# A change to a kernel

A Trainium2 kernel in Tile. Each change is traced through the code before it is run; then its result is given, and at the end why.

## The inputs

From the reference program:

~~~python
D_MODEL = 1024
BATCH = 1
SEQ = 1024
DEPTH = 2
HEAD_DIM = 64
N_RWKV_HEADS = 8
D_RWKV = N_RWKV_HEADS * HEAD_DIM
N_DIFF_HEADS = 4
D_DIFF = N_DIFF_HEADS * 2 * HEAD_DIM
DECAY_LORA = 64
AAA_LORA = 64
GATE_LORA = 128
RWKV_COLS = 3 * D_RWKV + DECAY_LORA + AAA_LORA + GATE_LORA
AB_COLS = RWKV_COLS + 3 * D_DIFF
RWKV_GN_EPS = 64e-5
ROPE_THETA = 500000.0
ROPE_DIM = HEAD_DIM // 4
Q_BLOCK = 128
CHUNK = 128
GMLP_GROUPS = 8
D_GMLP = D_MODEL
D_FF = 2816
CONV_W = 3
N_AB = (DEPTH + 1) // 2
N_C = DEPTH // 2
DEEPNORM_ALPHA = (2 * DEPTH) ** 0.25
DEEPNORM_BETA = (8 * DEPTH) ** -0.25
kernel_name = 'hybrid_rwkv7_diffattn_gmlp_convffn'
~~~

The reference program's inputs, by name, type and shape:

~~~text
x: float32 [1, 1024, 1024]
ab_w_in: float32 [1, 1024, 3328]
ab_shift_mu: float32 [1, 1792]
ab_w0: float32 [1, 512]
ab_w2: float32 [1, 64, 512]
ab_a0: float32 [1, 512]
ab_a2: float32 [1, 64, 512]
ab_g2: float32 [1, 128, 512]
ab_k_k: float32 [1, 512]
ab_k_a: float32 [1, 512]
ab_r_k: float32 [1, 8, 64]
ab_lnx_g: float32 [1, 512]
ab_lnx_b: float32 [1, 512]
ab_lam_q1: float32 [1, 64]
ab_lam_k1: float32 [1, 64]
ab_lam_q2: float32 [1, 64]
ab_lam_k2: float32 [1, 64]
ab_subln_g: float32 [1, 128]
ab_w_out: float32 [1, 1024, 1024]
c_w_in: float32 [1, 1024, 2048]
c_b_in: float32 [1, 2048]
c_ln_g: float32 [1, 1024]
c_ln_b: float32 [1, 1024]
c_w_s: float32 [1, 8, 128, 128]
c_b_s: float32 [1, 8, 128]
c_w_out: float32 [1, 1024, 1024]
ln1_g: float32 [2, 1024]
ln1_b: float32 [2, 1024]
ffn_w_up: float32 [2, 1024, 5632]
ffn_conv_w: float32 [2, 3, 2816]
ffn_conv_b: float32 [2, 2816]
ffn_w_down: float32 [2, 2816, 1024]
ln2_g: float32 [2, 1024]
ln2_b: float32 [2, 1024]
~~~

## The kernel

This version passes the check below. Parts that the changes do not touch are left out, as marked.

~~~python
import math
from contextlib import ExitStack, nullcontext
from itertools import chain, islice
import numpy as np
import concourse.bass as bass
import concourse.tile as tile
from concourse import mybir
PD = [2, 4, 6]
NSTD = int("3")
ROLL = (NSTD + 1) // 2
SQP = [1, 4]
CH = [2, 2, 2, 2, 2, 1]
CHL = int("3")
LP = [0, 3, 4]
PA = [999, 999, 999]
NE = int("5")
LNA = [0, 1, 2, 3, 4, 5, 6, 7]
LNV = [3, 5, 7]
AQ = [0]
AQC = [5]
WLO = "".split(",")
IDV = [9]
WLD = "-,A22,-,-,-,S1+S2".split(",")
DL = int("5")
MN = int("0")
LE = int("1")
FP = int("1")
HA = int("0")
LOV = "T1,T4"
LOG = "T1,T2,B22"
GRES = int("4")
# ... lines 32 to 34 left out
AF = mybir.ActivationFunctionType
ALU = mybir.AluOpType
PSUM = bass.MemoryType.PSUM
DRAM = bass.MemoryType.DRAM
P = 128
D = 1024
S = 1024
KT = D // P
HW = 512
NH = S // HW
FF = 2816
NFT = FF // P
NBANK = dict(zip(("pj", "sc", "at", "ch"), [2, 2, 2, 2]))
ALPHA = 4 ** 0.25
class Ring:
    def __init__(self, tiles):
        self.tiles, self.i = list(tiles), -1
    def __call__(self):
        self.i = (self.i + 1) % len(self.tiles)
        return self.tiles[self.i]
def cut(ts):
    return [t[:, i:i + HW] for t in ts for i in range(0, S, HW)]
class Builder:
    def __init__(self, tc, ctx, a):
# ... lines 59 to 62 left out
        self.const = ent(tc.tile_pool(name="const", bufs=1))
        self.wp = ent(tc.tile_pool(name="wp", bufs=2))
        self.xp = ent(tc.tile_pool(name="xp", bufs=1))
        self.dram = ent(tc.tile_pool(name="dram", bufs=1, space=DRAM))
        c = self.const
        ones = c.tile([P, 1], F32, name="onesD")
        nc.gpsimd.memset(ones, 1.0 / D)
        self.onesD = ones.broadcast_to([P, P])
        self.ident = c.tile([P, P], F32, name="ident")
        self.mhalf = c.tile([P, 8], F32, name="mhalf")
# ... lines 73 to 76 left out
    def xtile(self, i, dt=F32R):
        return self.xp.tile([P, HW], dt, tag=f"x{i}", bufs=2 * KT, name=self.uid("x"))
    def xtiles(self, i):
        return [(self.xtile(i), self.xtile(i)) for k in range(KT)]
    def xhl(self, xa, h):
        return xa[0] if h == 0 else [None] * 4 + xa[1][4:]
    def rsqrt(self, t):
        m = self.mhalf
        if len(t.shape) == 3:
            m = m.rearrange("p (a b) -> p a b", a=t.shape[1])
        else:
            m = m[:, :t.shape[1]]
        self.nc.gpsimd.tensor_tensor(out=t, in0=t, in1=m, op=ALU.pow)
    def turn(self, tag, n):
        self.turns[tag] = (self.turns.get(tag, -1) + 1) % n
        return f"{tag}{self.turns[tag]}"
    def again(self, src, tag, bufs=1, n=None, size=HW):
        return [src.tile([P, size], F32, tag=tag, bufs=bufs, name=self.uid(tag)) for i in range(n or bufs)]
    def gs_some(self):
        return cut([self.again(self.rw, t, size=S)[0] for t in ("LT00", "LT10", "MB0", "BK1")])
    def uid(self, s):
        self.n += 1
        return f"{s}{self.n}"
    def cload(self, name, shape, src=None, pool=None):
        t = (pool or self.const).tile(shape, F32, name=f"c_{name}")
        self.nc.sync.dma_start(t, self.a[name] if src is None else src)
        return t
    def split(self, src, hi, lo, eng=None):
        nc = self.nc
        nc.scalar.copy(hi, src)
        (eng or nc.gpsimd).tensor_tensor(out=lo, in0=src, in1=hi.bitcast(F32), op=ALU.subtract)
    def load_w(self, src, n=1024, extra=False):
        wp = self.wp
        raw = wp.tile([P, 1024], F32, tag="wraw", bufs=2, name=self.uid("wraw"))
# ... lines 111 to 116 left out
        else:
            hi, lo = [wp.tile([P, 1024], F32R, tag=t, bufs=3, name=self.uid(t)) for t in ("whi", "wlo")]
        self.split(raw[:, :n], hi[:, :n], lo[:, :n], self.weng)
        return hi, lo
    def mm3(self, ps, w, x, first, last, **kw):
        mm = self.nc.tensor.matmul
        (wh, wl), (xh, xl) = w, x
        mm(ps, wl, xh, start=first, stop=False, **kw)
        mm(ps, wh, xl, start=False, stop=False, **kw)
        self.last = mm(ps, wh, xh, start=False, stop=last, **kw).ins
    def gemm(self, *args):
        for _ in self.gemm_it(*args):
            pass
    def gemm_it(self, ps, w, xs, n, ks=None, first=True, last=True):
        ks = ks or range(n)
        for i, k in enumerate(ks):
            self.mm3(ps, (w[0][:, k * P:(k + 1) * P], w[1][:, k * P:(k + 1) * P]), xs[k], first and i == 0,
                     last and i == len(ks) - 1)
            yield
    class LN:
        pass
    def ln_new(self, c=slice(0, HW)):
        s = Builder.LN()
        s.eng, s.banks, s.side = self.nc.vector, None, None
        s.s1 = self.s1[:, c]
        s.n, s.c, s.w = 0, c, c.stop - c.start
        return s
    def ln_acc(self, s, z):
        if s.n == 0:
            s.z0 = z
        elif s.n == 1:
            s.eng.tensor_tensor(out=s.s1, in0=s.z0, in1=z, op=ALU.add)
        else:
            s.eng.tensor_tensor(out=s.s1, in0=s.s1, in1=z, op=ALU.add)
        s.n += 1
    def ln_finish(self, s, z, g, b, xhl=None, out=None):
        self.ln_apply(s, z, self.ln_stats(s, z), g, b, xhl, out)
    def ln_stats(self, s, z):
# ... lines 155 to 179 left out
        rt = self.const.tile([P, 4], F32, tag="rt", bufs=2, name=self.uid("lnrt"))[:, :nt]
# ... lines 181 to 213 left out
    def ffn(self, layer, xa, xd, lng, lnb, out=None, xout=None):
        nc, a, rw = self.nc, self.a, self.rw
        vec, act, pool, sync = nc.vector, nc.scalar, nc.gpsimd, nc.sync
        wup, wdq = a["w_up"][layer], a["w_dq"][layer]
        cw = self.const.tile([P, NFT, 4], F32, tag="cw", name=f"cw{layer}")
        sync.dma_start(cw, a["conv"][layer])
        gd = [self.dram.tile([P, S], F32, name=f"gd{layer}_{f}") for f in range(NFT)]
# ... lines 221 to 230 left out
        def operand(src, tiles, eng=None):
            hl = [tiles.pop(0) for _ in range(2)]
            self.split(src, *hl, eng)
            return hl
        sums = Ring([z[0][k] for k in (2, 6, 3, 7)])
        W = {f: {} for f in range(NFT)}
# ... lines 237 to 253 left out
        def gated(f, G):
            c = conv()
            vec.tensor_scalar(out=c, in0=G[:, 0:HW], scalar1=cw[:, f, 0:1], scalar2=cw[:, f, 3:4], op0=ALU.mult, op1=ALU.add)
            for j in (1, 2):
                vec.scalar_tensor_tensor(out=c, in0=G[:, j:j + HW], scalar=cw[:, f, j:j + 1], in1=c, op0=ALU.mult, op1=ALU.add)
            act.activation(c, c, AF.Silu)
            return c
        def store(f, h, c, v, eng=vec):
            eng.tensor_tensor(out=c, in0=c, in1=v, op=ALU.mult)
            sync.dma_start(gd[f][:, h * HW:(h + 1) * HW], c)
        norms = dict(zip(PA, (self.ln_mean, self.ln_var, self.ln_rs)))
        order = [0, None]
        def after(h=0):
            if h:
                return nullcontext()
            order[1] = norms.get(order[0], order[1])
            order[0] += 1
            return self.tc.issue_after(order[1]) if order[1] else nullcontext()
        def std(f, h):
            for _ in load_up(f, ("A11", "A12", "A21", "A22")):
                pass
            G = self.gate()
            for i, names in enumerate((("A11", "A12"), ("A21", "A22"))):
# ... lines 277 to 281 left out
                if i == 0:
                    act.copy(G[:, 2:], ps)
                    if h == 0:
                        pool.memset(G[:, 0:2], 0.0)
                        tails[f] = self.const.tile([P, 2], F32, tag="tail", bufs=NSTD, name=self.uid("tail"))
# ... lines 287 to 295 left out
        X = {"B11": xa[0][:4], "B21": xa[0][4:], "B22": xa[1][4:], "T1": [], "T2": [], "T3": [], "T4": []}
        def second(n, k, tiles):
            z11, z21, z12, z22 = z[0][k], z[0][k + 4], z[1][k], z[1][k + 4]
            o, x, y = {"T1": (z11, z12, z11), "T2": (z11, z22, z11), "T3": (z22, z22, z12), "T4": (z21, z21, z11)}[n]
            vec.tensor_tensor(out=o, in0=x, in1=y, op=ALU.subtract)
            X[n].append(operand(o, tiles, vec if n in LOV else pool))
# ... lines 302 to 304 left out
        def again(*tags):
            ts = f32r(sum([new(t) if t[0] in "LM" else self.again(rw, t) for t in tags], []))
            brief.extend(ts)
            return ts
# ... lines 309 to 314 left out
            def b12(k):
                self.split(z[1][k], *xa[1][k], vec if k in LNV else pool)
# ... lines 317 to 326 left out
        def prod(bank, f, n, x, first=False, after=nullcontext):
            while n not in W[f]:
                next(build)
            w = W[f].pop(n)
            for k in range(4):
                with after():
                    self.mm3(bank, [u[:, k * P:(k + 1) * P] for u in w], X[x][k], first and k == 0, k == 3, skip_group_check=True)
            wt.extend(w)
            if len(wt) > 1:
                next(build, None)
# ... lines 337 to 345 left out
        for i, f in enumerate(early):
# ... lines 347 to 351 left out
            ge[f] = self.dram.tile([P, HW], F32, name=f"ge{layer}_{f}")
# ... lines 353 to 395 left out
        NP = NFT // 2
# ... lines 397 to 402 left out
        G = {i: {} for i in range(NP)}
# ... lines 404 to 422 left out
        WQ = {(ci, q): {} for ci in range(len(chunks)) for q in range(4)}
# ... lines 424 to 432 left out
            def op(names, src, b):
                t = wt if len(wt) > 1 else gt
                hl = [t.pop(0) for _ in range(2)]
                self.split(src, *[v(u, b) for u in hl], vec if names[0] in WLD[ci] else pool)
                for i, n in enumerate(names):
                    WQ[ci, q][n] = hl, [[u[:, (j * b + i) * P:(j * b + i + 1) * P] for u in hl] for j in range(m)]
# ... lines 439 to 468 left out
        def acc(i, j, q, bank, first=False, c=slice(0, HW), ci=None):
            y = z[j][q + 4 * i][:, c]
            if j and ci in AQC and i in AQ:
                t = spare()
                act.copy(t, bank)
                pool.tensor_tensor(out=y, in0=y, in1=t, op=ALU.add)
            elif first:
                vec.scalar_tensor_tensor(out=y, in0=y, scalar=ALPHA, in1=bank, op0=ALU.mult, op1=ALU.add)
            else:
                vec.tensor_tensor(out=y, in0=y, in1=bank, op=ALU.add)
# ... lines 479 to 498 left out
        def p7():
            t = w7.pop(0)
            w4.append(t)
            oc, oq, A_ = t
            pd(A_, oc, oq, "S3", "T3", free=True)
            acc(1, 1, oq, A_, ci=oc)
        def p4():
            oc, oq, A_ = w4.pop(0)
            pd(A_, oc, oq, "A22", "T4", free=True)
            acc(1, 0, oq, A_, oc == 0)
        def p2():
            b, end = hold[q], ci == len(chunks) - 1
            pd(b, ci, q, "A12", "B21", ci == 0, True, end)
            if end:
                acc(0, 0, q, b)
        def p6():
            pd(A, ci, q, "S2", "T2")
            acc(0, 1, q, A, ci == 0, ci=ci)
            w7.append((ci, q, A))
        for ci, q in [(ci, q) for ci in range(len(chunks)) for q in range(4)]:
            if (ci, q) == (DL, 0):
                ra = Ring([rc(), rc(), ra(), ra()])
            A = ra()
# ... lines 522 to 551 left out
        def norm(h, c, s, zc):
            if out is None:
                xn.append(self.xtiles(h))
            fin.append((s, zc, self.ln_stats(s, zc), lng, lnb, xn[h] if xn else None, [o[:, c] for o in (xout or out)[h]]))
        def ln_new(c=slice(0, HW)):
            s = self.ln_new(c)
            if out is not None:
                s.eng = pool
                s.side = self.xtile(0, F32)[:, c]
            return s
# ... lines 562 to 595 left out
    def gmlp(self, xa, xd, lng, lnb, xout):
        nc, a = self.nc, self.a
        xn = []
        NT = HW // P
# ... lines 600 to 605 left out
        bu = gp.tile([P, KT], F32, name="bu")
        nc.sync.dma_start(bu, a["c_bu"])
        gb = gp.tile([P, 2, KT], F32, name="gb")
# ... lines 609 to 613 left out
        bd = gp.tile([P, KT], F32, name="bd")
# ... lines 615 to 625 left out
        for h in range(NH):
            vs = self.gs_some()
            v = [vs[2 * t:2 * t + 2] for t in range(NT)]
            st = [gp.tile([P, 2, 6], F32, tag="st", bufs=4, name=self.uid("st")) for t in range(NT)]
# ... lines 630 to 643 left out
            for t in range(NT):
                mv = gp.tile([P, 2], F32, tag="mv", bufs=2, name=self.uid("mv"))
                nc.vector.bn_aggr(out=mv, in_=st[t])
                rs = gp.tile([P, 1], F32, tag="rsv", bufs=2, name=self.uid("rsv"))
# ... lines 648 to 675 left out
    def out_proj(self, *args):
        for _ in self.out_proj_it(*args):
            pass
        return args[4]
    def out_proj_it(self, wo, ys, xd, z, s, parts=(range(KT),)):
        nc, vec = self.nc, self.nc.vector
        for i, ks in enumerate(parts):
            few = len(ks) < 3 and [self.load_w(wo[:, :, k * P:(k + 1) * P].rearrange("d p c -> p d c")) for k in ks]
            for d in range(KT):
                if i == 0:
                    nc.sync.dma_start(z[d], xd[d])
                w, pd = few or self.load_w(wo[d]), self.up()
                for j, k in enumerate(ks):
                    wk, c = (w[j], d) if few else (w, k)
                    self.mm3(pd, [u[:, c * P:(c + 1) * P] for u in wk], ys[k], j == 0, j == len(ks) - 1)
                    yield
                if i == 0:
                    vec.scalar_tensor_tensor(out=z[d], in0=z[d], scalar=ALPHA, in1=pd, op0=ALU.mult, op1=ALU.add)
                else:
                    vec.tensor_tensor(out=z[d], in0=z[d], in1=pd, op=ALU.add)
                if i == len(parts) - 1:
                    self.ln_acc(s, z[d])
C = 64
NC = HW // C
CDEC = math.exp(-0.5)
VF=[int(x) for x in "0,0,0,0".split(",")]
EN = "11010111,00001111,11111111,01111111,00010001,00000000,00000000".split(",")
TURNS = {"LT0": 3, "LT1": 3, "MB": 3, "BK": 2, "Z": 2, "Y": 2}
class Rwkv:
    def __init__(self, B, pool, ps):
        self.B, self.nc, self.pool, self.ps = B, B.nc, pool, ps
        nc = B.nc
        self.dq = nc.sync
        self.ident = B.ident
        self.last = pool.tile([P, 14], F32, name="lastc")
        nc.gpsimd.memset(self.last, 0.0)
        self.st = [pool.tile([P, C], F32, name=f"st{p}") for p in range(4)]
        for t in self.st:
            nc.gpsimd.memset(t, 0.0)
    def consts(self):
        B, pool = self.B, self.pool
        nc, a = B.nc, B.a
        self.mu = B.cload("mu", [P, 14], pool=pool)
        self.vec = B.cload("rvec", [P, 4, 7], pool=pool)
        for i in (0, 1, 3):
            nc.gpsimd.tensor_scalar(out=self.vec[:, :, i], in0=self.vec[:, :, i], scalar1=0.5, scalar2=None, op0=ALU.mult)
        self.mask = B.cload("cmask", [P, 3, C], pool=pool)
        self.rst = B.cload("rst", [P, P], a["rst"].broadcast_to([P, P]), pool=pool)
        self.bones = B.cload("bones", [P, P], pool=pool)
        self.low = B.cload("low", [P, 32], pool=pool)
    def t(self, tag, bufs=1, shape=(P, HW), dt=F32):
        if tag in TURNS:
            tag, bufs = self.B.turn(tag, TURNS[tag]), 1
        return self.pool.tile(list(shape), dt, tag=tag, bufs=bufs, name=self.B.uid(tag))
    def project(self, f, xa, w=None):
        nc, B = self.nc, self.B
        ps = self.ps.tile([P, HW], F32, tag="pj", bufs=NBANK["pj"], name=B.uid("pj"))
        yield from B.gemm_it(ps, w or B.load_w(B.a["w_rwkv"][f]), xa, KT)
        pr = self.t("pr", 2, (P, HW + 2))[:, 1:]
        nc.scalar.copy(pr[:, 1:], ps)
        nc.gpsimd.tensor_copy(pr[:, 0:1], self.last[:, f:f + 1])
        nc.gpsimd.tensor_copy(self.last[:, f:f + 1], pr[:, HW:])
        return pr
    def shift(self, f, pr, out, eng=None):
        nc = self.nc
        (eng or nc.gpsimd).tensor_tensor(out=out, in0=pr[:, :HW], in1=pr[:, 1:], op=ALU.subtract)
        nc.vector.scalar_tensor_tensor(out=out, in0=out, scalar=self.mu[:, f:f + 1], in1=pr[:, 1:], op0=ALU.mult, op1=ALU.add)
# ... lines 743 to 755 left out
    def lowrank(self, i, lw, xl, rows, tag="pj"):
        B = self.B
        ps = self.ps.tile([P, HW], F32, tag=tag, bufs=NBANK[tag], name=B.uid("pl"))
        B.nc.tensor.matmul(ps, lw[rows], xl[i][rows], start=True, stop=True)
        return ps
    def unit(self, h, p, xs, out):
# ... lines 762 to 764 left out
        O = [slice(0, 64), slice(64, 128)]
        T = [O[1], O[0]]
# ... lines 767 to 781 left out
        lw = self.t("lw", 2, (P, P))
        nc.sync.dma_start(lw, B.a["w_lora"][p][:, 0])
        sg = self.t("sg", 1)
        act.activation(sg, self.lowrank(0, lw, xl, O[0]), AF.Tanh, bias=w0, scale=0.5)
        dve.tensor_scalar(out=sg, in0=sg, scalar1=0.5, scalar2=0.5, op0=ALU.mult, op1=ALU.add)
        aa = self.t("aa", 1)
        act.activation(aa, self.lowrank(0, lw, xl, O[1]), AF.Tanh, bias=a0, scale=0.5)
# ... lines 789 to 791 left out
        alt.tensor_tensor(out=sg, in0=cs, in1=sg, op=ALU.subtract)
        e1, e2 = self.t("e1", 1), self.t("e2", 1)
        act.activation(e1, cs, AF.Exp, scale=-CDEC)
        act.activation(e2, cs, AF.Exp, scale=CDEC)
        act.activation(sg, sg, AF.Exp, scale=-CDEC)
        eL = self.t("eL", 2, (P, NC))
        pool.tensor_copy(eL, e1.rearrange("p (c t) -> p c t", t=C)[:, :, C - 1])
        yield True
        sq = cs
        act.activation(sq, k, AF.Square, scale=k_k)
        ns = self.ps.tile([P, 4, 2], F32, tag="pj", bufs=NBANK["pj"], name=B.uid("ns"))
        for i in range(4):
            nc.tensor.matmul(ns[:, i], sq[:, i * P:(i + 1) * P], self.bones[:, 0:P:C], start=True, stop=True)
        yield
        rn = self.t("rn", 2, (P, 4, 2))
        dve.tensor_scalar(out=rn, in0=ns, scalar1=1e-24, scalar2=4.0, op0=ALU.max, op1=ALU.mult)
        B.rsqrt(rn)
        KB = self.t("KB", 1, (P, NC, P))
        t = KB.rearrange("p c t -> p (c t)")[:, :HW]
        dve.tensor_copy(t.rearrange("p (i e d) -> p i e d", e=2, d=C), rn[:, :, :, None].broadcast_to([P, 4, 2, C]))
        nr = self.ps.tile([P, HW], F32, tag="pj", bufs=NBANK["pj"], name=B.uid("nr"))
        for i in range(4):
            nc.tensor.matmul(nr[:, i * P:(i + 1) * P], t[:, i * P:(i + 1) * P], self.ident, start=True, stop=True)
        kn = cs
        dve.scalar_tensor_tensor(out=kn, in0=k, scalar=k_k, in1=nr, op0=ALU.mult, op1=ALU.mult)
        dve.tensor_scalar(out=t, in0=aa, scalar1=1.0, scalar2=k_a, op0=ALU.subtract, op1=ALU.mult)
        dve.scalar_tensor_tensor(out=k, in0=t, scalar=1.0, in1=k, op0=ALU.add, op1=ALU.mult)
        dve.scalar_tensor_tensor(out=aa, in0=aa, scalar=1.0, in1=kn, op0=ALU.add, op1=ALU.mult)
        yield
        c3 = lambda x: x.rearrange("p (c t) -> p c t", t=C)
        LT = [self.t(f"LT{e}", 2, (P, NC, P)) for e in range(2)]
        for e in range(2):
            o = O[e]
            ca, cr = slice(64 * e, 64 * e + 64), slice(64 - 64 * e, 128 - 64 * e)
            dve.scalar_tensor_tensor(out=LT[e][o, :, ca], in0=c3(kn)[o], scalar=-2.0, in1=c3(sg)[o], op0=ALU.mult, op1=ALU.mult)
            alt2.tensor_tensor(out=LT[e][o, :, cr], in0=c3(r)[o], in1=c3(e1)[o], op=ALU.mult)
            dve.tensor_tensor(out=KB[o, :, ca], in0=c3(aa)[o], in1=c3(e2)[o], op=ALU.mult)
            dve.tensor_tensor(out=KB[o, :, cr], in0=c3(k)[o], in1=c3(e2)[o], op=ALU.mult)
        MB = self.t("MB", 2, (P, NC, P))
        for e in range(2):
            yield
            for c0 in range(0, NC, 4):
                pm = self.ps.tile([P, 4, P], F32, tag="pj", bufs=NBANK["pj"], name=B.uid("pm"))
                for i in range(4):
                    nc.tensor.matmul(pm[:, i], KB[O[e], c0 + i], LT[e][O[e], c0 + i], start=True, stop=True)
                m = self.mask[:, e:e + 2].rearrange("p a t -> p (a t)")[:, None, :].broadcast_to([P, 4, P])
                dve.tensor_tensor(out=MB[O[e], c0:c0 + 4], in0=pm[O[e]], in1=m[O[e]], op=ALU.mult)
                dve.tensor_tensor(out=LT[e][T[e], c0:c0 + 4], in0=pm[T[e]], in1=m[T[e]], op=ALU.mult)
        yield True
        dve.scalar_tensor_tensor(out=kn, in0=r, scalar=r_k, in1=k, op0=ALU.mult, op1=ALU.mult)
        bs = self.ps.tile([P, HW], F32, tag="pj", bufs=NBANK["pj"], name=B.uid("bs"))
        nc.tensor.matmul(bs, self.bones, kn, start=True, stop=True)
        bv = self.t("bv", 2)
        dve.tensor_tensor(out=bv, in0=v, in1=bs, op=ALU.mult)
        Z = self.t("Z", 2, (P, 2, NC, C))
        pt = self.ps.tile([P, 4, P], F32, tag="pj", bufs=NBANK["pj"], name=B.uid("vt"))
        for i in range(4):
            nc.tensor.transpose(pt[:, i], v[:, i * P:(i + 1) * P], self.ident)
        for e in range(2):
            for j in range(2):
                o = Z[T[e], e].rearrange("p (i j) v -> p i j v", j=2)[:, :, j]
                act.copy(o, pt[O[j], :, 64 * e:64 * e + 64])
        ke.tensor_tensor(out=KB, in0=KB, in1=eL[:, :, None].broadcast_to([P, NC, P]), op=ALU.mult)
        BK = self.t("BK", 2, (P, NC, P))
        for c0 in range(0, NC, 4):
            pk = self.ps.tile([P, 4, P], F32, tag="pj", bufs=NBANK["pj"], name=B.uid("pk"))
            for i in range(4):
                nc.tensor.transpose(pk[:, i], KB[:, c0 + i], self.ident)
            (dve.tensor_copy if bk is pool else act.copy)(BK[:, c0:c0 + 4], pk)
        yield True
        Q = 16
        d1 = B.dram.tile([2, 4, NC, Q, Q], F32, name=B.uid("d1"))
        d2 = B.dram.tile([2, 4, NC, Q, Q], F32, name=B.uid("d2"))
        for e in range(2):
            for b in range(4):
                rows = slice(64 * e + Q * b, 64 * e + Q * b + Q)
                self.dq.dma_start(d1[e, b].rearrange("c s t -> s c t"), MB[rows, :, rows])
        I = 8 * NC
        N = self.t("N", 1, (P, 32, 32)).rearrange("p a b -> p (a b)")[:, :Q * Q].rearrange("p (s t) -> p s t", t=Q)
        X = self.t("X", 1, (P, 8, Q))
        pool.memset(X, 0.0)
        for g in range(2):
            self.dq.dma_start(N[I * g:I * g + I], d1.rearrange("e b c s t -> (e b c) s t"))
            pool.memset(X[I * g:I * g + I].rearrange("p m t -> p (m t)")[:, g:8 * Q:Q + 2], 1.0)
        D0 = self.t("D0", 1, (P, NC, 32))
        pool.memset(D0, 0.0)
        for j in range(Q - 1):
            w, n = Q - 1 - j, j // 2 + 1
            t = self.t("sub", 1, (P, 40))[:, :n * w].rearrange("p (m t) -> p m t", t=w)
            dve.tensor_tensor(out=t, in0=X[:, 0:n, j:j + 1].broadcast_to([P, n, w]),
                              in1=N[:, j:j + 1, j + 1:].broadcast_to([P, n, w]), op=ALU.mult)
            self.sub = dve.tensor_tensor(out=X[:, 0:n, j + 1:], in0=X[:, 0:n, j + 1:], in1=t, op=ALU.add)
        for g in range(2):
            self.dq.dma_start(d2.rearrange("e b c (m g) t -> g (e b c) m t", g=2)[g], X[I * g:I * g + I])
        yield True
        XF = self.t("XT", 1, (P, NC, C))
        DT = self.t("XN", 1, (P, NC, 32))
        T1 = self.t("T1", 1, (P, NC, 32))
        p1 = self.ps.tile([P, 2, NC, 32], F32, tag="ch", bufs=NBANK["ch"], name=B.uid("p1"))
        H = [(slice(64 * e, 64 * e + 32), slice(64 * e + 32, 64 * e + 64)) for e in range(2)]
        R4 = [slice(i, i + 32) for i in range(0, P, 32)]
        for e in range(2):
            pool.memset(XF[H[e][0], :, 32:64], 0.0)
            for b in range(4):
                self.dq.dma_start(D0[64 * e + Q * b:64 * e + Q * b + Q, :, b % 2 * Q:b % 2 * Q + Q],
                                  d2[e, b].rearrange("c s t -> s c t"))
        dve.transpose(out=DT.rearrange("p c t -> p (c t)"), in_=D0.rearrange("p c t -> p (c t)"))
        for i, o in enumerate(R4):
            for c in range(NC):
                B.last = nc.tensor.matmul(p1[o, 0, c], MB[o, c, 32 * i:32 * i + 32], DT[o, c], start=True, stop=True,
                                          tile_position=(32 * i, 32 * i)).ins
        yield
        dve.tensor_tensor(out=T1, in0=p1[:, 0], in1=self.low[:, None, :].broadcast_to([P, NC, 32]), op=ALU.mult)
        for i, o in enumerate(R4):
            for c in range(NC):
                B.last = nc.tensor.matmul(p1[o, 1, c], D0[o, c], T1[o, c], start=True, stop=True, tile_position=(32 * i, 32 * i)).ins
        for lo, hi in H:
            dve.tensor_tensor(out=XF[lo, :, 0:32], in0=p1[lo, 1], in1=DT[lo], op=ALU.add)
        p0, p1 = p1, self.ps.tile([P, 2, NC, 32], F32, tag="ch", bufs=NBANK["ch"], name=B.uid("p1"))
        for i, o in ((1, R4[1]), (3, R4[3])):
            for c in range(NC):
                B.last = nc.tensor.matmul(p1[o, 1, c], T1[o, c], D0[o, c], start=True, stop=True, tile_position=(32 * i, 32 * i)).ins
        for lo, hi in H:
            dve.tensor_tensor(out=XF[hi, :, 32:64], in0=p0[hi, 1], in1=DT[hi], op=ALU.add)
            dve.tensor_tensor(out=D0[hi], in0=p1[hi, 1], in1=D0[hi], op=ALU.add)
        for e, (lo, hi) in enumerate(H):
            for c in range(NC):
                B.last = nc.tensor.matmul(p1[hi, 0, c], MB[lo, c, 64 * e + 32:64 * e + 64], XF[lo, c, 0:32], start=True, stop=True,
                                          tile_position=(64 * e, 64 * e + 32)).ins
        yield
        for lo, hi in H:
            act.copy(T1[hi], p1[hi, 0])
        for e, (lo, hi) in enumerate(H):
            for c in range(NC):
                B.last = nc.tensor.matmul(p1[hi, 1, c], D0[hi, c], T1[hi, c], start=True, stop=True,
                                          tile_position=(64 * e + 32, 64 * e + 32)).ins
        yield
        for lo, hi in H:
            act.copy(XF[hi, :, 0:32], p1[hi, 1])
        for x, cols in ((BK, lambda e: slice(64 * e, 64 * e + 64)), (MB, lambda e: slice(64 - 64 * e, 128 - 64 * e))):
            pf = self.ps.tile([P, NC, C], F32, tag="ch", bufs=NBANK["ch"], name=B.uid("pf"))
            for c in range(NC):
                for e, o in enumerate(O):
                    B.last = nc.tensor.matmul(pf[o, c], XF[o, c], x[o, c, cols(e)], start=True, stop=True).ins
            for e, o in enumerate(O):
                (act.copy if e or VF[0] else dve.tensor_copy)(x[o, :, cols(e)], pf[o])
            yield
        Y = self.t("Y", 1, (P, NC, C))
        dg = self.t("dg", 1, (P, NC, C))
        for o in O:
            pool.tensor_tensor(out=dg[o], in0=self.ident[o, o][:, None, :].broadcast_to([C, NC, C]),
                               in1=eL[o, :, None].broadcast_to([C, NC, C]), op=ALU.mult)
        for e in range(2):
            pool.tensor_copy(Z[O[e], e, 0], self.st[p][O[e]])
        yield True
        for c in range(NC):
            bk = self.ps.tile([P, 4, C], F32, tag="ch", bufs=NBANK["ch"], name=B.uid("ch"))
            ry, s2 = bk[:, 0:2], bk[:, 2]
            def mm(o, l, r, start=False, stop=True):
                B.last = nc.tensor.matmul(o, l, r, start=start, stop=stop, skip_group_check=True).ins
            for e in range(2):
                mm(ry[:, e], LT[e][:, c], Z[:, e, c], start=e == 0, stop=False)
                mm(s2[O[e]], dg[O[e], c], Z[O[e], e, c], stop=False)
            for e in range(2):
                (zcopy if e else act.copy)(Z[O[e], e, c], ry[O[e], e])
            yield
            for e in range(2):
                mm(s2[O[e]], BK[:, c, 64 * e:64 * e + 64], Z[:, e, c])
            for e in range(2):
                (zcopy if e else act.copy)(Z[O[e], e, c + 1] if c + 1 < NC else self.st[p][O[e]], s2[O[e]])
            for e in range(2):
                mm(ry[T[e], e], MB[O[e], c, 64 - 64 * e:128 - 64 * e], Z[O[e], e, c])
            for e in range(2):
                (ycopy if e else act.copy)(Y[T[e], c], ry[T[e], e])
            yield
        yield True
        m = self.t("gm", 1, (P, NC))
        with B.tc.issue_after(self.sub.ins):
            dve.reduce_sum(out=m, in_=Y, axis=mybir.AxisListType.X)
        pool.tensor_scalar(out=m, in0=m, scalar1=1.0 / C, scalar2=None, op0=ALU.mult)
        gng = [pool if h and v else dve for v in VF[1:4]]
        gng[0].tensor_tensor(out=Y, in0=Y, in1=m[:, :, None].broadcast_to([P, NC, C]), op=ALU.subtract)
        y2 = self.t("y2", 1, (P, NC, C))
        act.activation(y2, Y, AF.Square)
        dve.reduce_sum(out=m, in_=y2, axis=mybir.AxisListType.X)
        dve.tensor_scalar(out=m, in0=m, scalar1=1.0 / C, scalar2=64e-5, op0=ALU.mult, op1=ALU.add)
        B.rsqrt(m)
        gng[1].tensor_tensor(out=Y, in0=Y, in1=m[:, :, None].broadcast_to([P, NC, C]), op=ALU.mult)
        tag = "ch" if h and p == 3 else "pj"
        pt = self.ps.tile([P, 4, P], F32, tag=tag, bufs=NBANK[tag], name=B.uid("yt"))
        for i in range(4):
            nc.tensor.transpose(pt[:, i], Y[:, 2 * i:2 * i + 2].rearrange("p c v -> p (c v)"), self.ident)
        yf = self.t("y2", 1)
        for e in range(2):
            for j in range(2):
                o = yf[O[e]].rearrange("p (i j t) -> p i j t", j=2, t=C)[:, :, j]
                act.copy(o, pt[O[j], :, 64 - 64 * e:128 - 64 * e])
        lg = self.t("lw", 2, (P, P))
        nc.sync.dma_start(lg, B.a["w_lora"][p][:, 1])
        pg = self.lowrank(1, lg, xl, slice(0, P), tag)
        dve.tensor_scalar(out=yf, in0=yf, scalar1=lnx_g, scalar2=lnx_b, op0=ALU.mult, op1=ALU.add)
        gng[2].tensor_tensor(out=yf, in0=yf, in1=bv, op=ALU.add)
        dve.tensor_tensor(out=yf, in0=yf, in1=pg, op=ALU.mult)
        out(yf)
class QKV:
    def __init__(self, B, pool, ps):
        self.B, self.pool, self.ps = B, pool, ps
        self.q = B.dram.tile([8, 64, S], F32, name="qd")
        self.k = B.dram.tile([8, 64, S], F32, name="kd")
        self.v = B.dram.tile([S, HW], F32, name="vd")
    def t(self):
        return self.pool.tile([P, S], F32, tag="qe", bufs=3, name=self.B.uid("qe"))[:, :HW]
    def qk(self, i, f, xs):
        B, nc = self.B, self.B.nc
        wt = B.load_w(B.a["w_qk"][4 * i + f])
        sc = (0.125, 1.0)[i]
        for h in range(NH):
            ps = self.ps.tile([P, HW], F32, tag="sc", bufs=NBANK["sc"], name=B.uid("pq"))
            yield from B.gemm_it(ps, wt, xs[h], KT)
            dst = (self.q, self.k)[i][:, :, h * HW:(h + 1) * HW]
            o = self.t()
            nc.scalar.mul(o, ps, sc)
            if f:
                nc.scalar.dma_start(dst[:, 16 * f:16 * f + 16], o)
                continue
            w = self.t()
            for j in range(2):
                nc.scalar.mul(w[64 * j:64 * j + 64], ps[64 - 64 * j:128 - 64 * j], sc)
            for j, x in enumerate((o, w)):
                nc.gpsimd.tensor_tensor(out=x, in0=x, in1=self.rope[h][:, j], op=ALU.mult)
            nc.gpsimd.tensor_tensor(out=o, in0=o, in1=w, op=ALU.add)
            for j in range(2):
                nc.scalar.dma_start(dst[:, 8 * j:8 * j + 8], o[64 * j:64 * j + 64])
    def load_rope(self):
        self.rope = [self.pool.tile([P, 2, HW], F32, tag=self.B.turn("BK", 2), name=self.B.uid("rope")) for h in range(NH)]
        for h in range(NH):
            self.B.nc.sync.dma_start(self.rope[h], self.B.a["rope"][h])
    def vt(self, h, t2, xs):
        B, nc = self.B, self.B.nc
        ps = [self.ps.tile([P, HW], F32, tag="sc", bufs=NBANK["sc"], name=B.uid("pv")) for _ in range(2)]
# ... lines 1032 to 1044 left out
NHD = 4
AE = [0, 0, 0]
RW = int("2")
NSC, NAT = NBANK["sc"], NBANK["at"]
QT = S // P
class Attn:
    def __init__(self, B, pool, ps, q, k, v, out, ident):
# ... lines 1052 to 1054 left out
        t = lambda name, shape, dt=F32: pool.tile(shape, dt, name=name)
# ... lines 1056 to 1062 left out
        lam = w[:, :256].rearrange("p (i d) -> p i d", d=64)
        nc.sync.dma_start(w[:, :256], a["lam"].broadcast_to([P, 256]))
        nc.vector.tensor_tensor(out=lam[:, 0:2], in0=lam[:, 0:2], in1=lam[:, 2:4], op=ALU.mult)
        ls = t("lams", [P, 2])
        nc.vector.reduce_sum(out=ls, in_=lam[:, 0:2], axis=mybir.AxisListType.X)
        nc.scalar.activation(ls, ls, AF.Exp)
        self.nlam = t("nlam", [P, 1])
        nc.vector.tensor_tensor(out=self.nlam, in0=ls[:, 1:2], in1=ls[:, 0:1], op=ALU.subtract)
        nc.vector.tensor_scalar(out=self.nlam, in0=self.nlam, scalar1=-0.2, scalar2=None, op0=ALU.add)
        self.sg = t("subg", [P, 1])
        nc.sync.dma_start(self.sg, a["subln_g"])
        nc.vector.tensor_scalar(out=self.sg, in0=self.sg, scalar1=0.8, scalar2=None, op0=ALU.mult)
        self.operands(0)
    def operands(self, i):
        x = lambda dt=F32R: self.B.xtile(i, dt)
        self.q = [[x() for j in range(2)] for c in range(2)]
        self.kh = [[x() for j in range(2)] for c in range(2)]
        self.kl = [[x() for j in range(2)] for c in range(2)]
        self.v = [x(F32) for j in range(2)]
        self.at = [x(F32) for j in range(2)]
    def t(self):
        return self.pool.tile([P, S], F32, tag="qe", bufs=3, name=self.B.uid("ap"))
    def small(self, tag, n, bufs=2):
        return self.pool.tile([P, n], F32, tag=tag, bufs=bufs, name=self.B.uid(tag))
    def load(self, h):
        B, nc = self.B, self.nc
        for j in range(2):
            nc.sync.dma_start(self.v[j].rearrange("p (t d) -> p t d", d=P),
                              self.vd.rearrange("(j t p) f -> j p t f", p=P, j=2)[j][:, :, h * P:(h + 1) * P])
        for c in range(2):
            for src in (self.kd, self.qd):
                raw = self.t() if h != RW else B.wp.tile([P, S], F32, tag="wraw", bufs=2, name=B.uid("araw"))
                for e in range(2):
                    nc.sync.dma_start(raw[64 * e:64 * e + 64], src[2 * h + c])
                for j in range(2):
                    r = raw[:, j * HW:(j + 1) * HW]
                    if src is self.kd:
                        B.split(r, self.kh[c][j], self.kl[c][j])
                    else:
                        q = self.q[c][j]
                        nc.scalar.copy(q, r)
                        nc.gpsimd.tensor_tensor(out=q[64:], in0=r[64:], in1=q[64:].bitcast(F32), op=ALU.subtract)
    def head(self, h):
        B, nc, ident = self.B, self.nc, self.ident
        if h == 2:
            self.operands(1)
        self.load(h)
        yield
        X = mybir.AxisListType.X
        tail = None
        for qt in range(QT):
            j4 = qt % 4
            if j4 == 0:
                o4, ss, inv = self.small("o4", HW, 1), self.small("ss", 4), self.small("inv", 4)
            n = (qt + 1) * P
            nch = (n + HW - 1) // HW
            l = self.small("l", 2)
            A = [None, None]
            for c in (1, 0):
                p = self.t()
                A[c] = p
                m = 3e38
                for s in range(nch):
                    w = min(HW, n - s * HW)
                    ps = self.ps.tile([P, HW], F32, tag="sc", bufs=NSC, name=B.uid("sc"))
                    q = self.q[c][qt // 4][:, j4 * P:(j4 + 1) * P]
                    for i, k in enumerate((self.kl, self.kh)):
                        nc.tensor.matmul(ps[:, :max(w, 256)], q, k[c][s][:, :max(w, 256)], start=i == 0, stop=i == 1)
                    d = w - P if s == nch - 1 else w
                    for a, b, add in ((0, d, self.zero.broadcast_to([P, d])), (d, w, self.mask)):
                        if a < b:
                            mx = self.small("mx", 1, 4)
                            nc.vector.tensor_tensor_reduce(out=p[:, s * HW + a:s * HW + b], in0=ps[:, a:b], in1=add, scale=-1.0,
                                                           scalar=m, op0=ALU.add, op1=ALU.min, accum_out=mx)
                            m = mx
                nc.scalar.activation(p[:, :n], p[:, :n], AF.Exp, bias=m, scale=-1.0, accum_out=l[:, c:c + 1])
            f = self.small("f", 1)
            nc.vector.reciprocal(out=f, in_=l[:, 1:2])
            nc.vector.tensor_scalar(out=f, in0=f, scalar1=l[:, 0:1], scalar2=self.nlam, op0=ALU.mult, op1=ALU.mult)
            nc.vector.reciprocal(out=inv[:, j4:j4 + 1], in_=l[:, 0:1])
            nc.vector.scalar_tensor_tensor(out=A[0][:, :n], in0=A[1][:, :n], scalar=f, in1=A[0][:, :n], op0=ALU.mult,
                                           op1=ALU.add)
            for s in range(nch):
                w = min(HW, n - s * HW)
                pt = self.ps.tile([P, HW], F32, tag="at", bufs=NAT, name=B.uid("tr"))
                for i in range(w // P):
                    nc.tensor.transpose(pt[:, i * P:(i + 1) * P], A[0][:, s * HW + i * P:s * HW + (i + 1) * P], ident)
                (nc.vector.tensor_copy if AE[0] > (qt * 2 + s) % 3 else nc.scalar.copy)(self.at[(s + qt) % 2][:, :w], pt[:, :w])
            po = self.ps.tile([P, P], F32, tag="at", bufs=NAT, name=B.uid("av"))
            for kt in range(qt + 1):
                nc.tensor.matmul(po, self.at[(kt // 4 + qt) % 2][:, kt % 4 * P:(kt % 4 + 1) * P],
                                 self.v[kt // 4][:, kt % 4 * P:(kt % 4 + 1) * P], start=kt == 0, stop=kt == qt)
            oc = o4[:, j4 * P:(j4 + 1) * P]
            if AE[1] > qt % 2:
                nc.vector.tensor_scalar(out=oc, in0=po, scalar1=inv[:, j4:j4 + 1], scalar2=None, op0=ALU.mult)
            else:
                nc.scalar.mul(oc, po, inv[:, j4:j4 + 1])
            nc.scalar.activation(po, oc, AF.Square, accum_out=ss[:, j4:j4 + 1])
            if j4 == 3:
                nc.vector.tensor_scalar(out=ss, in0=ss, scalar1=1.0 / P, scalar2=1e-5, op0=ALU.mult, op1=ALU.add)
                B.rsqrt(ss)
                for j in range(4):
                    nc.vector.tensor_scalar(out=o4[:, j * P:(j + 1) * P], in0=o4[:, j * P:(j + 1) * P],
                                            scalar1=ss[:, j:j + 1], scalar2=None, op0=ALU.mult)
                pt = self.ps.tile([P, HW], F32, tag="at", bufs=NAT, name=B.uid("ot"))
                for j in range(4):
                    nc.tensor.transpose(pt[:, j * P:(j + 1) * P], o4[:, j * P:(j + 1) * P], ident)
                nc.scalar.mul(o4, pt, self.sg)
                self.out(qt // 4, h, o4)
            yield
CHAIN_PRIO, SUB_PRIO, GN_PRIO, MID_PRIO, DEC_PRIO = 3000, 2500, 2000, 500, 500
NQ = 60, 36, 48, 48, 0, 0, 0, 0, 0
AT = 0, 0, 0, 9, 9, 9, 8, 0
PIN = 1
MIX = 3, 3, 3, 3, 3, 3, 4, 3
LY,RY = 5, 1
FR = 3, 3, 2.5, 3, 3, 3
AO = 0
WE = 0, 0, 0, 0, 1, 1, 1, 1
WM = 1, 0, 0, 0, 1, 1, 1, 1
AT0 = 3
HD = 1
W6,W7,FC = 48, 40, 1
def program(tc, ctx, a, out):
    nc = tc.nc
    B = Builder(tc, ctx, a)
    pool = B.rw = ctx.enter_context(tc.tile_pool(name="rw", bufs=1))
    ps = ctx.enter_context(tc.tile_pool(name="ps", bufs=1, space=PSUM))
    R = Rwkv(B, pool, ps)
    Q = QKV(B, pool, ps)
    yr = B.dram.tile([NH, KT, P, HW], F32, name="yr")
    xs = [None] * NH
    ys = [[None] * KT for h in range(NH)]
    def load_x(h):
        xs[h] = B.xtiles(h)
        for k in range(KT):
            raw = Q.t() if h else R.t(("r", "v", "sg", "aa", "cs", "e1", "e2", "dg")[k])
            nc.sync.dma_start(raw, a["x"][h, k])
            B.split(raw, *xs[h][k], nc.vector if k % 2 or not h else nc.gpsimd)
    def y_out(h, k, t):
        if k == KT - 1 or (h, k) == (1, 3):
            ys[h][k] = (B.xtile(h), B.xtile(h))
            B.split(t, *ys[h][k])
        else:
            (nc.sync if k < 4 else nc.scalar).dma_start(yr[h, k], t)
    def load_y(h, ks):
        for k in ks:
            ys[h][k] = (B.xtile(h), B.xtile(h))
            raw = Q.t() if RY else B.wp.tile([P, S], F32, tag="wraw", bufs=2, name=B.uid("yraw"))[:, :HW]
            nc.sync.dma_start(raw, yr[h, k])
            B.split(raw, *ys[h][k], nc.vector if k % 2 else nc.gpsimd)
    again = B.again
    qkv = ([(Q.qk, i, f, xs) for f in range(4) for i in range(2)] + [(Q.vt, h, t, xs) for t in range(2) for h in range(NH)])
    units = [R.unit(h, p, xs, lambda t, h=h, p=p: y_out(h, p, t)) for h in range(NH) for p in range(4)]
    def stage(u, prio=0):
        with tc.high_priority(prio):
            while not next(units[u], True):
                pass
    def it_qkv():
        for f, *args in qkv:
            yield from f(*args)
    def it_front(u):
        B.weng = (nc.vector, nc.gpsimd)[WE[u]]
        if u == 4:
            yield from R.half(xs[1])
        for end in units[u]:
            if end:
                break
            yield
    def it_mid(u):
        stage(u, DEC_PRIO)
        yield
        end = False
        while not end:
            with tc.high_priority(MID_PRIO):
                end = next(units[u])
            yield
    def mix(it, slow, n):
        k = 0
        next(slow)
        for _ in it:
            k += 1
            if k % n == 0:
                next(slow, None)
            yield
        for _ in slow:
            pass
    def pull(it, n):
        for _ in range(n):
            next(it, None)
    def weave(u, it, n, na=0):
        last, done, j = None, 0, 0
        while True:
            with tc.issue_after(last) if last and PIN > 1 else nullcontext(), tc.high_priority(CHAIN_PRIO):
                if next(units[u], True):
                    return
            last = B.last
            want = int(n[0] + j * n[1])
            with tc.issue_after(last) if PIN else nullcontext():
                pull(it, want - done)
            last, done, j = B.last, max(done, want), j + 1
            for _ in range((j * na + AO) // 16 - ((j - 1) * na + AO) // 16):
                next(attn)
    B.weng = nc.vector
    w = [B.load_w(a["w_rwkv"][12])]
    load_x(0)
    B.weng = nc.gpsimd
    w.append(B.load_w(a["w_rwkv"][13]))
    it = R.half(xs[0], w)
    pull(it, HD)
    nc.sync.dma_start(B.ident, a["ident"])
    R.consts()
    pull(it, 1000)
    ln = [[B.cload(f"{n}{s}", [P, KT], a[n][s]) for s in range(4)] for n in ("ln_g", "ln_b")]
    for _ in it_front(0):
        pass
    Q.load_rope()
    load_x(1)
    fq = it_qkv()
    pull(mix(chain(it_front(1), islice(fq, NQ[0])), it_mid(0), MIX[0]), 1000)
    stage(0, MID_PRIO)
    pull(mix(chain(it_front(2), islice(fq, NQ[1])), it_mid(1), MIX[1]), 1000)
    stage(0, SUB_PRIO)
    stage(0, SUB_PRIO)
    for i in range(8):
        if i < 7:
            if i > 0:
                stage(i - 1, GN_PRIO)
            stage(i + 1, MID_PRIO)
            stage(i + 1, SUB_PRIO)
        if i == AT0:
            pull(fq, 1000)
            A = Attn(B, pool, ps, Q.q, Q.k, Q.v, lambda j, hd, t: y_out(j, 4 + hd, t), R.ident)
            attn = (x for hd in range(4) for x in A.head(hd))
            next(attn)
        B.weng = (nc.vector, nc.gpsimd)[WM[i]]
        if i == LY:
            load_y(0, range(6))
        if i < 6:
            fill = chain(it_front(i + 3) if i < 5 else (), islice(fq, NQ[i + 2]))
            total = (24 + 16 * (i == 1)) * (i < 5) + NQ[i + 2]
            fill = mix(fill, it_mid(i + 2), MIX[i + 2])
        elif i == 6:
            B.up = lambda: ps.tile([P, HW], F32, tag="pj", bufs=NBANK["pj"], name=B.uid("wo"))
            B.acc = [[again(pool, t)[0] for t in ("r", "v", "sg", "aa", "cs", "e1", "e2")] + again(pool, "k", 2, 1)]
            B.s1, = again(pool, "k", 2, 1)
            B.s2 = again(pool, "lx0") + again(pool, "lx1", 2, 1)
            B.gate = Ring(again(pool, "pr", 2, size=HW + 2))
            st = [B.ln_new() for h in range(NH)]
            fill = fill0 = B.out_proj_it(a["w_out"], ys[0], a["x"][0], B.acc[0], st[0], (range(6), (6, 7)))
            total = W6
        else:
            stage(6, GN_PRIO)
            load_y(0, (6,))
            load_y(1, (0, 1, 2, 4, 5, 6))
            B.acc.append(cut([again(pool, t, size=S)[0] for t in ("LT02", "LT12", "MB2", "BK0")]))
            fill1 = B.out_proj_it(a["w_out"], ys[1], a["x"][1], B.acc[1], st[1], ((0, 1, 2, 4, 5, 6), (3, 7)))
            fill = chain(fill0, fill1)
            total = W7
        weave(i, fill, (FC, max(total / 16, FR[i] if i < 6 else 0)), AT[i])
        if i < 6:
            pull(fill, 1000)
        if i < 7:
            weave(i + 1, iter(()), (0, 0))
    stage(7, GN_PRIO)
    pull(fill0, 1000)
    banks = [again(ps, t, NBANK[t]) for t in ("ch", "at", "sc", "pj")]
    banks = sum(banks, [])
    B.ln = Ring(banks[:2])
    B.up = Ring(banks[2:])
    B.sq = Ring(again(pool, "bv", 2))
    xa = []
    xd = [B.dram.tile([NH, KT, P, HW], F32, name=f"xd{i}") for i in range(3)]
    xd = [[[t[h, d] for d in range(KT)] for h in range(NH)] for t in xd]
    def norm(h, s):
        xa.append(B.xtiles(h))
        B.ln_finish(s, B.acc[h], ln[0][0], ln[1][0], B.xhl(xa, h), xd[0][h])
    norm(0, st[0])
    pull(fill1, 1000)
    norm(1, st[1])
    B.conv = Ring(again(pool, "lx1", 2, 1))
    xa = B.ffn(0, xa, xd[0], ln[0][1], ln[1][1], xout=xd[1])
    xa = B.gmlp(xa, xd[1], ln[0][2], ln[1][2], xd[2])
    B.ffn(1, xa, xd[2], ln[0][3], ln[1][3], out=[[out[h, d] for d in range(KT)] for h in range(NH)])
f32 = np.float32
SEQ, DM, FFD, RWKV_COLS = 1024, 1024, 2816, 1792
def w_tiles(w):
    k, f = w.shape
    return np.ascontiguousarray(w.reshape(k // 128, 128, f // 128, 128).transpose(2, 1, 0, 3)).reshape(f // 128, 128, k)
def w_rows(w):
    k, f = w.shape
    return np.ascontiguousarray(w.reshape(k // 256, 2, 128, f // 512, 512).transpose(3, 0, 2, 1, 4)).reshape(
        f // 512, k // 256, 128, 1024)
def cols(v):
    return np.ascontiguousarray(v.reshape(-1, 128).T)
def layout(i):
    a = {}
    a["x"] = np.ascontiguousarray(i["x"][0].T.reshape(8, 128, 2, 512).transpose(2, 0, 1, 3))
    w = i["ab_w_in"][0]
    a["w_rwkv"] = w_tiles(w[:, :RWKV_COLS])
    d = np.arange(512).reshape(8, 64)
    perm = np.concatenate([d[:, 0:8].ravel(), d[:, 8:16].ravel()] + [d[:, 16 * f:16 * f + 16].ravel() for f in (1, 2, 3)])
    qk = w[:, RWKV_COLS:RWKV_COLS + 1024]
    a["w_qk"] = np.concatenate([w_tiles(qk[:, :512][:, perm]), w_tiles(qk[:, 512:][:, perm])])
    a["w_v"] = w_rows(w[:, RWKV_COLS + 1024:])[0]
    a["mu"] = cols(i["ab_shift_mu"][0])
    a["rvec"] = np.ascontiguousarray(np.stack(
        [cols(i[n][0].reshape(-1)) for n in ("ab_w0", "ab_a0", "ab_k_k", "ab_k_a", "ab_r_k", "ab_lnx_g", "ab_lnx_b")], 2))
    lo = np.stack([np.concatenate([i["ab_w2"][0], i["ab_a2"][0]]).reshape(128, 4, 128), i["ab_g2"][0].reshape(128, 4, 128)], 2)
    a["w_lora"] = np.ascontiguousarray(lo.transpose(1, 0, 2, 3))
    a["lam"] = np.concatenate([i[n][0] for n in ("ab_lam_q1", "ab_lam_q2", "ab_lam_k1", "ab_lam_k2")])[None]
    a["subln_g"] = np.ascontiguousarray(i["ab_subln_g"][0][:, None])
    a["w_out"] = w_tiles(i["ab_w_out"][0])
    wi = i["c_w_in"][0]
    a["c_wu"] = w_tiles(wi[:, :DM])
    a["c_wv"] = w_rows(wi[:, DM:])
    a["c_wo"] = w_tiles(i["c_w_out"][0])
    a["c_bu"] = cols(i["c_b_in"][0, :DM])
    a["c_bv"] = np.ascontiguousarray(i["c_b_in"][:, DM:])
    a["c_ln"] = np.ascontiguousarray(np.stack([cols(i["c_ln_g"][0]), cols(i["c_ln_b"][0])], 1))
    a["c_ws"] = np.ascontiguousarray(i["c_w_s"][0].transpose(2, 0, 1))
    a["c_bs"] = i["c_b_s"][0].reshape(1, -1)
    a["w_up"] = np.stack([w_tiles(i["ffn_w_up"][j]) for j in range(2)])
    w = np.roll(i["ffn_w_down"].reshape(2, 11, 2, 128, 2, 4, 128), -ROLL, 1)
    w = np.stack([w[:, :, 0, :, 0], w[:, :, 1, :, 0], w[:, :, 1, :, 1], w[:, :, 0, :, 1]], 3)
    a["w_dq"] = np.ascontiguousarray(w.transpose(0, 1, 4, 2, 3, 5)).reshape(2, 11, 4, 128, 512)
    a["conv"] = np.ascontiguousarray(np.concatenate([i["ffn_conv_w"], i["ffn_conv_b"][:, None]], 1).reshape(
        2, 4, 22, 128).transpose(0, 3, 2, 1))
    for n in ("g", "b"):
        a["ln_" + n] = np.stack([cols(i[f"ln{k}_{n}"][j]) for j in range(2) for k in (1, 2)])
    s, t = np.arange(128) % 64, np.arange(64)
    strict, incl = (s[:, None] < t).astype(f32), (s[:, None] <= t).astype(f32)
    a["cmask"] = np.stack([strict, incl, strict], 1)
    a["rst"] = (np.arange(128) % 64 != 0).astype(f32)[None]
    a["low"] = (s[:, None] % 32 >= 16) & (np.arange(32) < 16)
    a["bones"] = np.kron(np.eye(2), np.ones((64, 64))).astype(f32)
    a["ident"] = np.eye(128, dtype=f32)
    a["tril"] = np.tril(np.ones((128, 128), f32))
    a["tri"] = np.triu(np.ones((128, 128), f32))
    inv = f32(500000.0) ** (-np.arange(0, 16, 2, dtype=f32) / f32(16))
    ang = np.arange(SEQ, dtype=f32)[None] * inv[:, None]
    c, sn = np.cos(ang).astype(f32), np.sin(ang).astype(f32)
    tab = np.stack([np.tile(c, (16, 1)), np.concatenate([np.tile(-sn, (8, 1)), np.tile(sn, (8, 1))])])
    a["rope"] = np.ascontiguousarray(tab.reshape(2, 128, 2, 512).transpose(2, 1, 0, 3))
    return {k: np.ascontiguousarray(v, dtype=f32) for k, v in a.items()}
def kernel(**inputs):
    import concourse.bacc as bacc
    from concourse.bass_utils import run_bass_kernel_spmd
    a = layout({k: np.asarray(v) for k, v in inputs.items()})
    nc = bacc.Bacc("TRN2", target_bir_lowering=False, num_devices=1, dynamic_dma_scratch_size=1024)
    aps, arrays = {}, {}
    for k, v in a.items():
        arrays[f"in_{k}_dram"] = v
        aps[k] = nc.dram_tensor(f"in_{k}_dram", v.shape, mybir.dt.from_np(v.dtype), kind="ExternalInput").ap()
    out = nc.dram_tensor("out_0_dram", (NH, KT, P, HW), F32, kind="ExternalOutput").ap()
    with tile.TileContext(nc, schedule_with_timeline_sim=True) as tc:
        with ExitStack() as ctx:
            program(tc, ctx, aps, out)
    r = run_bass_kernel_spmd(nc, [arrays], core_ids=[0])
    y = np.asarray(r.results[0]["out_0_dram"])
    return np.ascontiguousarray(y.transpose(0, 3, 1, 2)).reshape(1, S, D)
~~~

## The check

Each version is built for the chip and then run in the instruction-level simulator with its race detector on. The run must end, and the outputs must be finite and agree with the reference within bounds. A version can fail by a data race, a semaphore race, a deadlock, NaN or inf, wrong values, a read of memory that it has not written, or a refusal by the build. The simulator fills memory that was never written with NaN and refuses most reads of bytes that still belong to an earlier tile. Tile gives a tile its slot at its first write; tiles of one tag take their slots in the order in which the code first writes them, while other ready work may be reordered; a deadlock over slots is found when the kernel is built.

## Change 1, to the kernel above

~~~diff
--- before.py
+++ after.py
@@ -905,6 +905,7 @@
         for i, o in enumerate(R4):
             for c in range(NC):
                 B.last = nc.tensor.matmul(p1[o, 1, c], D0[o, c], T1[o, c], start=True, stop=True, tile_position=(32 * i, 32 * i)).ins
+        yield
         for lo, hi in H:
             dve.tensor_tensor(out=XF[lo, :, 0:32], in0=p1[lo, 1], in1=DT[lo], op=ALU.add)
         p0, p1 = p1, self.ps.tile([P, 2, NC, 32], F32, tag="ch", bufs=NBANK["ch"], name=B.uid("p1"))
@@ -1176,13 +1177,14 @@
 PIN = 1
 MIX = 3, 3, 3, 3, 3, 3, 4, 3
 LY,RY = 5, 1
-FR = 3, 3, 2.5, 3, 3, 3
+FR = 3, 3, 1, 1, 1, 0
 AO = 0
 WE = 0, 0, 0, 0, 1, 1, 1, 1
 WM = 1, 0, 0, 0, 1, 1, 1, 1
 AT0 = 3
 HD = 1
-W6,W7,FC = 48, 40, 1
+W6, W7, FC = 48, 40, 1
+MF = 12, 12, 8, 8, 8, 0, 8, 0
 def program(tc, ctx, a, out):
     nc = tc.nc
     B = Builder(tc, ctx, a)
@@ -1319,11 +1321,11 @@
             fill1 = B.out_proj_it(a["w_out"], ys[1], a["x"][1], B.acc[1], st[1], ((0, 1, 2, 4, 5, 6), (3, 7)))
             fill = chain(fill0, fill1)
             total = W7
-        weave(i, fill, (FC, max(total / 16, FR[i] if i < 6 else 0)), AT[i])
+        weave(i, fill, (FC, max((total - MF[i]) / 16, FR[i] if i < 6 else 0)), AT[i])
+        if i < 7:
+            weave(i + 1, fill, (MF[i] / 6, MF[i] / 6))
         if i < 6:
             pull(fill, 1000)
-        if i < 7:
-            weave(i + 1, iter(()), (0, 0))
     stage(7, GN_PRIO)
     pull(fill0, 1000)
     banks = [again(ps, t, NBANK[t]) for t in ("ch", "at", "sc", "pj")]
~~~

### Trace

1. The hunks, in order.
   - `unit` gains a plain `yield` after the `p1[o, 1, c]` matmuls (tag `ch`; `XF`, `DT`, `T1`).
   - `FR` falls from 3, 3, 2.5, 3, 3, 3 to 3, 3, 1, 1, 1, 0; `MF` is new.
   - `weave(i, fill, ...)` uses `(total - MF[i]) / 16`.
   - `weave(i + 1, ...)` now draws from `fill` and comes before `pull(fill, 1000)`. This moves trace positions for tags `pj`, `wraw`, `whi`, `wlo` and the readers of `x1`.

2. The new yield. The inverse stage had plain yields after the first `p1` matmuls, after `MB`·`XF`, after `D0`·`T1`, and twice for `pf`: five. Now there are six, which matches `MF[i] / 6`. `p1` stays the same object across the yield, and `B.last` is a PE matmul. The stage allocates only `ch` banks, while the fill's printed PSUM tags are `pj` and `sc`, so no bank is shared. This closes.

3. Which stage does `weave(i + 1)` run? `stage(i + 1, SUB_PRIO)` ends with the `d2` writes, so it runs the inverse. It reads unit i+1's `MB`, `BK`, `eL` and `D0`. `eL` has two slots, and the fill makes only unit i+2's. `issue_after(last)` points to an earlier matmul. Nothing is overtaken.

4. i = 6. The first weave pulls int(1 + 15·2.5) = 38 and the second about 8 more (7 if the float falls short), so 45 or 46; before it was int(1 + 15·3) = 46. `range(6)` over 8 `d` gives 48 yields, so `ys[0][6]`, loaded at i = 7, is not reached early. One `pd` stays open in `pj` across `stage(6, GN_PRIO)`, and `yt` and `pl` follow each other through the other slot. This closes.

5. i = 5. `chain((), islice(fq, 0))` is empty, so the first pull drains `mix` whole. `FR` 0 still pulls int(1) = 1. This closes.

6. i = 4: how far is `fill` when attention advances? `fill` wraps `it_front(7)`, with `total` = 24, i.e. three projections of `KT` = 8 yields. The old count was int(1 + 15·3) = 46, which finished it. The new count is max((24 − 8)/16, 1) = 1, so by j = 15 int(1 + 15) = 16 pulls have been made. Two projections are traced; the third is not begun.

7. Attention position. `next(attn)` runs once at i = 3, then 9 times in `weave(3)`: 10. In `weave(4)` come 9 more, the ninth when j reaches 16, after the last pull: 19. A head yields 1 + `QT` = 9 times, so call 19 enters `head(2)`, where `if h == 2: self.operands(1)` and `self.load(h)` run.

8. What does this need? `operands(1)` makes 4+4+4+2+2 = 16 tiles of tag `x1`, with `bufs=2 * KT` = 16. `xs[1]` has 16 tiles there (8 hi, 8 lo), and each projection reads all of them through `gemm_it(..., xa, KT)`. The third projection of unit 7 is traced later, from `weave(5, fill, (8/6, 8/6))` on, so no `x1` slot is released before its matmuls.

9. Can the scheduler just run those matmuls first? Their weights come from `B.load_w(B.a["w_rwkv"][f])`, called when the projection starts, with `raw` in tag `wraw`, `bufs=2`. `load(2)` has `h == RW`, so its four `raw` tiles are also `tag="wraw"`, first written before that weight. The first two take both slots. They are freed only by `B.split(r, self.kh[c][j], self.kl[c][j])` and by the copy and the subtract into `self.q`, whose outputs need `x1` slots.

10. The cycle: `x1` slot ← third projection's matmuls ← weight `raw` in `wraw` ← release of `araw` ← splits into `kh`/`kl`/`q` ← `x1` slot. Priority cannot break it, since the order within a tag is fixed. Before the change, 46 pulls placed the whole projection ahead of `load(2)`, so no such cycle stood.

11. The projection calls of `unit` are among omitted lines. The count 24 and `project`'s default load fit one weight load per projection; only a preload of all three would evade the `wraw` link. At i = 3 call 10 enters `head(1)`, which allocates no new operands. `operands(0)` at i = 3 comes after `front(3)` at i = 0, so `x0` has no such cycle.

12. Weighing: the new yield and the i = 6 counts hold. The slot cycle at i = 4 through `x1` and `wraw` does not depend on timing, and it is met when slots are allotted. A deadlock at build is forecast.

Verdict before the run: it deadlocks (chance of passing: 7 in 100).

### Result

The version deadlocked.

~~~text
DeadlockException: Deadlock detected!
Tile cw1_15494 (needed by I-15495, InstDMACopy from kernel.py::219) is waiting for a slot of tag 'cw' of pool 'const' (bufs=1); all of that tag's slots are held by cw0_8761.
Tile x1022_5714 (needed by I-5718, InstDMACopy from kernel.py::1091) is waiting for a slot of tag 'x1' of pool 'xp' (bufs=16); all of that tag's slots are held by x55_362, x56_363, x57_364, x58_365, x59_366, x60_367, x61_368, x62_369, x63_370, x64_371, x65_372, x66_373, x67_374, x68_375, x69_376, x70_377.
Tile araw1028_5734 (needed by I-5735, InstDMACopy from kernel.py::1097) is waiting for a slot of tag 'wraw' of pool 'wp' (bufs=2); all of that tag's slots are held by araw1026_5720, araw1027_5727.
Tile X1277_7009 (needed by I-7010, InstMemset from kernel.py::872) is waiting for a slot of tag 'X' of pool 'rw' (bufs=1); all of that tag's slots are held by X1063_6052.
Tile lw1265_6961 (needed by I-6962, InstDMACopy from kernel.py::991) is waiting for a slot of tag 'lw' of pool 'rw' (bufs=2); all of that tag's slots are held by lw1051_6004, lw1101_6156.
Tile D01278_7015 (needed by I-7016, InstMemset from kernel.py::877) is waiting for a slot of tag 'D0' of pool 'rw' (bufs=1); all of that tag's slots are held by D01064_6058.
Tile XT1467_7755 (needed by I-7759, InstMemset from kernel.py::894) is waiting for a slot of tag 'XT' of pool 'rw' (bufs=1); all of that tag's slots are held by XT1252_6758.
Tile r1294_7064 (needed by I-7084, InstDMACopy from kernel.py::686) is waiting for a slot of tag 'r' of pool 'rw' (bufs=1); all of that tag's slots are held by r1099_6150.
If the tiles on a line above must be live at the same time, raise bufs= for their tag or give some of them another tag.
  line 1420, in kernel: with tile.TileContext(nc, schedule_with_timeline_sim=True) as tc:
~~~

## Trying a fix

Steps 6 to 10 found this fault. x1022 is the first `v` tile of `operands(1)`; x55 to x70 are the sixteen tiles of `xs[1]`; araw1028 waits behind araw1026 and araw1027 in `wraw`. `FR[4]` = 1 set it off; a repair must trace `it_front(7)` before call 19.

~~~diff
--- before.py
+++ after.py
@@ -1178,5 +1178,5 @@
 MIX = 3, 3, 3, 3, 3, 3, 4, 3
 LY,RY = 5, 1
-FR = 3, 3, 1, 1, 1, 0
+FR = 3, 3, 1, 1, 2, 0
 AO = 0
 WE = 0, 0, 0, 0, 1, 1, 1, 1
~~~

At i = 4 the last pull now reaches int(1 + 15·2) = 31, past the 24 projection yields, so every read of `xs[1]` and its weights precede `load(2)`. Keeping 1.5 would give 23, one short. The draws of `weave(5)` then likely find an empty fill; those at i = 0 to 3 and 6 remain. `head(1)` at i = 3 takes neither `x1` nor `wraw`. The 24 rests partly on left-out lines, and a second hidden cycle is the remaining risk. Chance of passing: 87 in 100.

The patched version passed the check.

The run confirms that tracing more of the front before call 19 is enough, though the patched version was not run on a chip. The patch cures the fault by order, but likely leaves `weave(5)` at i = 4 nothing to draw; the yield count rests partly on left-out lines. In the paragraph before the patch, "must trace" is too strong: `RW` picks the head that uses `wraw`, so a change there might also break the cycle, untried.

## Why change 1 failed

The deciding rule, stated in the check, is that tiles of one tag are first written in code order. The scheduler may move other ready work, but it cannot let a later weight overtake an earlier raw tile for a slot. Before the change the pull rate at i = 4, not any rule of the tags, kept the last readers ahead of the new tiles.

On a chip. The build stops while the instructions are being ordered, so no program exists and nothing reaches a chip.

The trace in hindsight. The trace's forecast of a deadlock was right. Steps 6 to 10 decided it, and the message bears out both ends of their cycle.

Steps 3, 6 and 11 rested partly on omitted lines of `unit`: where its early stages end, and how each projection loads its weights. The deadlock speaks against step 11's way out, a preload of all three weights. The "only" in that step is too strong: a load of the third weight alone before call 19 would have evaded the `wraw` link too. The i = 6 counts of step 4 stand unchanged in the patched version, which passes.

To carry over. When a change slows or splits a filler generator, recount at each interleaved call whether every reader of the old tiles is traced before new tiles of the same tag are written. Then look for a second shared tag, such as a weight staging buffer, that stops the late readers from running first.
